# A change to a kernel

A Trainium2 kernel in raw Bass. Each change is traced through the code before it is run; then its result is given, and at the end why.

## The inputs

From the reference program:

~~~python
D_MODEL = 1024
BATCH = 1
SEQ = 256
DEPTH = 1
DEC_BATCH = 8
DEC_SEQ = 4
PAST_LEN = 2048
PAGE_SIZE = 128
N_META = 16
D_CONV = D_MODEL
CONV_W = 31
DN_HEADS = 8
DN_DK = 128
DN_DV = 128
DN_QK = DN_HEADS * DN_DK
DN_V = DN_HEADS * DN_DV
DN_QKV = 2 * DN_QK + DN_V
SHORT_W = 4
CHUNK = 64
O_GLU = 0
O_Q = O_GLU + 2 * D_CONV
O_K = O_Q + DN_QK
O_V = O_K + DN_QK
O_Z = O_V + DN_V
O_A = O_Z + DN_V
O_B = O_A + DN_HEADS
O_GATE = O_B + DN_HEADS
IN_COLS = O_GATE + 2 * D_MODEL
N_EXPERTS = 32
TOP_K = 4
D_FF = D_MODEL
SWIGLU_LIMIT = 7.0
SWIGLU_ALPHA = 1.702
MOE_BLOCK = 128
EPS = 1e-6
kernel_name = 'hybrid_conformer_gdn_moe_step'
_drawn_inputs = setup_inputs
def setup_inputs(seed: int = 0) -> dict:
    key = jax.random.key(seed)
    ks = jax.random.split(key, 32)
    f32 = jnp.float32
    nrm = lambda k, shape, s: jax.random.normal(k, shape, f32) * s
    dt = jnp.exp(jax.random.uniform(ks[12], (DEPTH, DN_HEADS), f32, np.log(1e-3), np.log(1e-1)))
    return {
        'x_prompt': nrm(ks[0], (BATCH, SEQ, D_MODEL), 1.0),
        'x_sample': nrm(ks[1], (DEC_BATCH, DEC_SEQ, D_MODEL), 1.0),
        'state_conf_conv': nrm(ks[2], (DEPTH, DEC_BATCH, CONV_W - 1, D_CONV), 0.5),
        'state_dn_conv': nrm(ks[3], (DEPTH, DEC_BATCH, SHORT_W - 1, DN_QKV), 1.0),
        'state_dn_S': nrm(ks[4], (DEPTH, DEC_BATCH, DN_HEADS, DN_DK, DN_DV), 0.5),
        'meta_tokens': nrm(ks[5], (N_META, D_MODEL), 1.0),
        'norm_mix': 1.0 + nrm(ks[6], (DEPTH, D_MODEL), 0.02),
        'w_in': nrm(ks[7], (DEPTH, D_MODEL, IN_COLS), D_MODEL ** -0.5),
        'w_conf_dw': nrm(ks[8], (DEPTH, CONV_W, D_CONV), CONV_W ** -0.5),
        'b_conf_dw': nrm(ks[9], (DEPTH, D_CONV), 0.02),
        'ln_conf_g': 1.0 + nrm(ks[10], (DEPTH, D_CONV), 0.02),
        'ln_conf_b': nrm(ks[11], (DEPTH, D_CONV), 0.02),
        'w_conf_out': nrm(ks[13], (DEPTH, D_CONV, D_MODEL), D_CONV ** -0.5),
        'b_conf_out': nrm(ks[14], (DEPTH, D_MODEL), 0.02),
        'w_dn_conv': nrm(ks[15], (DEPTH, SHORT_W, DN_QKV), SHORT_W ** -0.5),
        'dn_a_log': jnp.log(jax.random.uniform(ks[16], (DEPTH, DN_HEADS), f32, 1.0, 16.0)),
        'dn_dt_bias': dt + jnp.log(-jnp.expm1(-dt)),
        'dn_norm_w': 1.0 + nrm(ks[17], (DEPTH, DN_DV), 0.02),
        'w_dn_out': nrm(ks[18], (DEPTH, DN_V, D_MODEL), DN_V ** -0.5),
        'w_out': nrm(ks[19], (DEPTH, D_MODEL, D_MODEL), D_MODEL ** -0.5),
        'norm_ffn': 1.0 + nrm(ks[20], (DEPTH, D_MODEL), 0.02),
        'w_router': nrm(ks[21], (DEPTH, D_MODEL, N_EXPERTS), D_MODEL ** -0.5),
        'b_router': nrm(ks[22], (DEPTH, N_EXPERTS), 0.01),
        'w_up': nrm(ks[23], (DEPTH, N_EXPERTS, D_MODEL, 2 * D_FF), D_MODEL ** -0.5),
        'b_up': nrm(ks[24], (DEPTH, N_EXPERTS, 2 * D_FF), 0.02),
        'w_down': nrm(ks[25], (DEPTH, N_EXPERTS, D_FF, D_MODEL), D_FF ** -0.5),
        'b_down': nrm(ks[26], (DEPTH, N_EXPERTS, D_MODEL), 0.02),
        'norm_final': 1.0 + nrm(ks[27], (D_MODEL,), 0.02),
    }
def setup_inputs(seed=0):
    import zlib
    import numpy as np
    out = dict(_drawn_inputs(seed))
    spreads = {}
    factors = {'b_up': 5.39, 'b_down': 6.266, 'norm_final': 3.094}
    for name, (base, spread) in spreads.items():
        noise = np.random.default_rng([zlib.crc32(name.encode()), seed]).standard_normal(out[name].shape)
        drawn = base * np.exp(spread * noise) if base else spread * noise
        out[name] = __import__('jax').numpy.asarray(drawn.astype(out[name].dtype))
    for name, factor in factors.items():
        out[name] = (out[name] * factor).astype(out[name].dtype)
    return out
~~~

## The kernel

This version passes the check below. Parts that the changes do not touch are left out, as marked.

~~~python
import concourse.bass as bass
from concourse import mybir
from contextlib import ExitStack
import math
F32 = mybir.dt.float32
I32 = mybir.dt.int32
U32 = mybir.dt.uint32
ALU = mybir.AluOpType
ACT = mybir.ActivationFunctionType
AX = mybir.AxisListType
P = 128
D = 1024
KC = D // P
META = 16
SEQ = 256
NB, NS = 8, 4
PT = META + SEQ
T = PT + NB * NS
# ... lines 19 to 21 left out
SW = 4
SH = SW - 1
UW = CH + PT + NB * (CH + NS)
QW = SH + PT + NB * (SH + NS)
NE = 32
TOPK = 4
SL = 32
G = P // SL
W = D // G
XB = ((T - META) * TOPK - NE) // SL
# ... lines 32 to 34 left out
NMORE = -(-(T - META) // SL) - 1
# ... lines 36 to 48 left out
R_DW, R_NMIX, R_BDW, R_LNG, R_LNB, R_BCO, R_DN = 0, 31, 32, 33, 34, 35, 36
R_NF = R_DN + 3 * SW
NROWS = R_NF + 1
WRING = 4
A_UH = WRING * 2048
A_SQ = A_UH
A_XNT = A_UH + KC * UW
A_PRE = A_XNT + KC * T
A_XN = A_PRE + 8 * QW
A_PROW = A_XN + 3 * D
A_CH = A_PROW + D
A_KN = A_PRE + 8 * QW
A_QO = A_KN + KC * T
# ... lines 62 to 66 left out
ARENA = 24576
def steps(names):
    return {name: i + 1 for i, name in enumerate(names.split())}
PE_STEP = steps("spread sums rows u qk ktr vtr umtr zt1 v1 zt2 v2 zt3 v3 ks vnm sm qs vns os ot")
DVE_STEP = steps("gb sums dt_arg dt uu qk kd x0 x1 x2 x3 vmm s r o scaled out")
ACT_STEP = steps("packed exps dt vb zt1 zt2 zt3 oq vns root")
POOL_STEP = steps("const um kmask qmask0 um0 qmask um1 um2 um3 vm0 vm1")
def first(b):
    return isinstance(b, int) and b == 0
XROWS = [128, 128, 48]
# ... lines 77 to 82 stand in the diff
    return slice(128 * c, 128 * c + HROWS[c])
def build(nc, a):
    ctx = ExitStack()
    with ctx:
        def sb(name, shape, dt=F32):
            return ctx.enter_context(nc.sbuf_tensor(name, shape, dt))
        def sem(name):
            return ctx.enter_context(nc.semaphore(name))
        y_d = nc.dram_tensor("y_d", (NE * SL + P * XPAD, D), F32, kind="Internal").ap()
        arena = sb("arena", [P, ARENA])
        xrow = sb("xrow", [P, 3, D])
        acc = sb("acc", [P, KC, T])
        qkv = sb("qkv", [P, 24, T])
        zs = sb("zs", [P, H, T])
        gate = sb("gate", [P, 2 * KC, T])
        pcol = sb("pcol", [P, KC, NROWS])
        ident = sb("ident", [P, P])
        ones = sb("ones", [P, P])
# ... lines 101 to 137 left out
        credit = small(2)
        wring = arena[:, 0:WRING * 2048].rearrange("p (s k n) -> p s k n", s=WRING, k=KC)
        uh = arena[:, A_UH:A_XNT].rearrange("p (k n) -> p k n", k=KC)
        xnT = arena[:, A_XNT:A_PRE].rearrange("p (k n) -> p k n", k=KC)
# ... lines 142 to 147 stand in the diff
        dh = arena[:, A_DH:A_DH + 24 * 24].rearrange("p (k n) -> p k n", k=24)
        utail = arena[:, A_DH + 576:A_DH + 576 + KC * 62].rearrange("p (k n) -> p k n", k=KC)
        samp = temps[:, 3072:3072 + KC * NB * NS].rearrange("p (k n t) -> p k n t", k=KC, n=NB)
        qtail = temps[:, 4144:4144 + 24 * 32].rearrange("p (k n) -> p k n", k=24)
        uout = arena[0:62, A_QO + 1024:A_QO + 2048]
        qout = arena[:, A_PACK:A_PACK + 1024].rearrange("p (b n) -> p b n", b=2)
        def unit(n, w=1):
            if n < 5:
                return temps[:, n * 1024:(n + w) * 1024]
            return arena[:, A_UNIT + (n - 5) * 1024:A_UNIT + (n - 5 + w) * 1024]
        def heads(u, R):
            return u[:, 0:H * R].rearrange("p (h n) -> p h n", h=H)
# ... lines 160 to 163 left out
        s0 = arena[:, A_S0:A_S0 + 8192].rearrange("p (h n v) -> p h n v", h=H, n=NB)
        pack_off = [A_PACK]
        def pack(n, parts):
            v = arena[:, pack_off[0]:pack_off[0] + n * parts]
# ... lines 168 to 171 left out
        vmask = [arena[:, A_PACK + 1024 * g:A_PACK + 1024 * (g + 1)].rearrange("p (n v) -> p n v", n=NB) for g in range(2)]
# ... lines 173 to 195 left out
        def o_tok(c):
            return qkv[:, 16:24, h_cols(c)]
        proj = arena[:, A_PROJ:A_PROJ + 8192].rearrange("p (k n) -> p k n", k=KC)
        wout = arena[:, A_UNIT:A_UNIT + 8192].rearrange("p (k n) -> p k n", k=KC)
        sq = arena[:, A_SQ:A_SQ + KC * T].rearrange("p (k n) -> p k n", k=KC)
        mu = temps[:, 1024:1024 + T]
        rsc = temps[:, 1024 + T:1024 + 2 * T]
        sqh = [temps[:, T * i:T * (i + 1)] for i in range(3)]
        norms = [arena[:, o:o + KC * T].rearrange("p (k n) -> p k n", k=KC) for o in (A_UH, A_KN)]
# ... lines 205 to 227 left out
        def moe_q(n):
            v = qflat[:, moe_off[0]:moe_off[0] + n]
            moe_off[0] += n
            assert moe_off[0] <= 24 * T
# ... lines 232 to 240 left out
        ltr = moe_q(N2)
        tbase, selcol = moe_q(NT + 2), moe_q(NT + 1)
        gt = moe_q(N2)
        pgt = [moe_q(N2) for _ in range(LAST)]
# ... lines 245 to 247 left out
        wup = [arena[:, 2048 * k:2048 * (k + 1)] for k in range(KC)]
        wdn = [arena[:, A_PROJ + 1024 * k:A_PROJ + 1024 * (k + 1)] for k in range(KC)]
# ... lines 250 to 255 left out
        bank = [ctx.enter_context(nc.psum_tensor(f"bank{i}", [P, 512], F32)) for i in range(8)]
# ... lines 257 to 259 left out
        names = """y_zeroed x_in par_in small_in hist_in chist_in const_ready pool_chain dve_chain act_chain
            rstd_ready scales_ready job_done job_evac ab_done win_used win_bank_free u_ready
# ... lines 262 to 275 left out
        win_in = [sem(f"win_in{i}") for i in range(WRING)]
# ... lines 277 to 288 left out
        def tok2(v):
            return v[:, PT:T].rearrange("p (n t) -> p n t", n=NB)
        @block.sync
        def _(sp):
            for dst, src in ((xrow[:, 0, :], a["x_prompt"][0, 0:128, :]),
                             (xrow[:, 1, :], a["x_prompt"][0, 128:256, :]),
# ... lines 295 to 309 stand in the diff
                glu_load(pair)
            sp.dma_start(wab[:, :, :], w_in_v[:, :, O_A:O_GATE]).then_inc(s["small_in"], 16)
            sp.dma_start(alog, a["dn_a_log"].to_broadcast((P, H))).then_inc(s["small_in"], 16)
            sp.dma_start(dtb, a["dn_dt_bias"].to_broadcast((P, H))).then_inc(s["small_in"], 16)
# ... lines 314 to 316 left out
            def win_group(it, col0, weights=w_in_v, first_ring=False):
                for j in range(WRING):
                    sp.wait_ge(s["win_used"], 2 * (j // 2) + 6 if first_ring else WRING * it + j - (WRING - 1))
                    sp.dma_start(wring[:, j, :, :], weights[:, :, bass.ds(col0 + 256 * j, 256)]).then_inc(win_in[j], 16)
# ... lines 321 to 323 left out
            with sp.Fori(5, 7) as it:
                win_group(it, it * 1024 + (2 * D - 5 * 1024))
# ... lines 326 to 330 left out
            win_group(7, 4 * D)
            win_group(8, 0, a["w_conf_out"][0].rearrange("(k p) n -> p k n", p=P))
            sp.wait_ge(s["tail_evac"], 4)
            for b, q in ((0, 0), (0, 1), (0, 2), (0, 3), (1, 0), (1, 1)):
                cols = slice(2048 * b + 512 * q, 2048 * b + 512 * (q + 1))
# ... lines 336 to 342 stand in the diff
            sp.wait_ge(s["sn_done"], 4)
            sp.wait_ge(s["packed_pe"], PE_STEP["ot"])
            sp.dma_start(proj[:, :, :], a["w_dn_out"][0].rearrange("(k p) n -> p k n", p=P)).then_inc(s["projd_in"], 16)
# ... lines 346 to 352 left out
            sp.dma_start(nfin, a["norm_final"].rearrange("(a n) -> a n", a=1).to_broadcast((P, D))
# ... lines 354 to 382 left out
            for dst, src in ((a["y_prompt"][0, 0:128, :], xn2[:, 0, :]),
                             (a["y_prompt"][0, 128:256, :], xn2[:, 1, :]),
                             (a["y_sample"].rearrange("n t d -> (n t) d"), xn2[0:32, 2, :])):
                sp.dma_start(dst, src).then_inc(s["out_done"], 16)
            sp.wait_ge(s["out_done"], 48)
        @block.gpsimd
        def _(pool):
            n = [0]
            def then(ins):
                n[0] += 1
                ins.then_inc(s["pool_chain"], 1)
                pool.wait_ge(s["pool_chain"], n[0])
# ... lines 395 to 397 left out
            for v, c in ((ident, 0.0), (ones, 1.0), (causal, 1.0), (lmask, 0.0)):
# ... lines 399 to 401 left out
            nc.gpsimd.iota(iota_t, pattern=[[1, iota_t.shape[1]]], base=0, channel_multiplier=0,
# ... lines 403 to 406 left out
            then(nc.gpsimd.affine_select(out=ident[:], in_=ident[:], compare_op=ALU.not_equal, fill=1.0, base=0,
# ... lines 408 to 416 left out
            nc.gpsimd.tensor_tensor(strict[:], causal[:], ident[:], ALU.subtract)
# ... lines 418 to 420 left out
            pool.dma_start(y_d[NE * SL:NE * SL + P * XPAD, :].rearrange("(p a) n -> p a n", p=P),
                           gate[:, 0:4, :].rearrange("p k n -> p (k n)")[:, 0:D].unsqueeze(1).to_broadcast((P, XPAD, D))
                           ).then_inc(s["y_zeroed"], 16)
            pool.dma_start(a["cs"][0, :, 0:CH - NS, :], a["state_conf_conv"][0, :, NS:CH, :]
                           ).then_inc(s["sampleconf_out"], 16)
            u_samples = uh[:, :, CH + PT:UW].rearrange("p k (n t) -> p k n t", n=NB)
            conf_samples = acc[:, :, PT:T].rearrange("p k (n t) -> p k n t", n=NB)
# ... lines 428 to 434 stand in the diff
            nc.gpsimd.tensor_tensor(conf_samples, conf_samples, per_channel(R_BDW), ALU.add).then_inc(s["samp_chain"], 1)
            with pool.Fori(1, CW) as tap:
                pool.wait_ge(s["samp_chain"], tap * 2)
                nc.gpsimd.tensor_tensor(samp, u_samples[:, :, :, bass.ds(tap, NS)], per_channel(tap + R_DW), ALU.mult
# ... lines 439 to 443 left out
            nc.gpsimd.tensor_scalar(zs[:, :, TS], zs[:, :, TS], dnw, None, ALU.mult).then_inc(s["zs_ready"], 1)
# ... lines 445 to 452 left out
            blocks(same_m, META)
# ... lines 454 to 464 left out
            nc.gpsimd.tensor_copy(spread[:, 0, :].rearrange("p (h t) -> p h t", h=H),
                                  ident[0:48, 32:48].unsqueeze(1).to_broadcast((48, H, META)))
            nc.gpsimd.tensor_copy(spread[:, 1, :].rearrange("p (j t) -> p j t", j=4),
                                  ident[0:48, 0:32].unsqueeze(1).to_broadcast((48, 4, 32)))
# ... lines 469 to 487 left out
            def packed_level(lev):
                parts = slice(0, 3) if lev < 2 else slice(0, 1)
                if lev == 0:
                    pool.wait_ge(s["packed_dve"], DVE_STEP["uu"])
                    pool.wait_ge(s["packed_pe"], PE_STEP["rows"])
# ... lines 493 to 499 left out
            def token_masks(dst, src, n_heads):
                pool.wait_ge(s["packed_act"], ACT_STEP["packed"])
                nc.gpsimd.tensor_tensor(dst, src.rearrange("p (j t) -> p j t", t=32).unsqueeze(2).to_broadcast((P, n_heads, NB, 32)),
# ... lines 503 to 546 left out
            def selected(b):
                if not first(b):
# ... lines 549 to 606 left out
        def _(pe):
            mm = nc.tensor.matmul
            pe.wait_ge(s["const_ready"], 1)
            def turn_many(b, parts):
                for src, col in parts:
# ... lines 612 to 644 stand in the diff
            def win_round(it, steps=range(WRING), cols=slice(0, T)):
                for j in steps:
                    pe.wait_ge(s["win_bank_free"], it * WRING + (j + 1))
                    win_step(it, j, xnT, cols)
            def glu_round(it):
                for j in range(WRING):
# ... lines 651 to 656 stand in the diff
                    if n >= 4:
                        pe.wait_ge(s["l2_root"], n - 3)
                    mm(bank[4 + n % 4][:, 0:T], ones[:], sqh[n % 3], start=True, stop=True).then_inc(s["l2_sum"], 1)
            glu_round(0)
            history_turns()
            glu_round(1)
            with pe.Fori(2, 4) as it:
                win_round(it, cols=TS)
            pe.wait_ge(s["small_in"], 48)
            for c, (rows, cols) in enumerate((((0, 128), h_cols(0)), ((0, 128), h_cols(1)), ((0, 32), h_cols(2)),
                                              ((32, 48), slice(0, META)))):
                for k in range(KC):
                    last = mm(bank[6][rows[0]:rows[1], 16 * min(c, 2):16 * min(c, 2) + 16], xnT[:, k, cols], wab[:, k, :],
                              start=(k == 0), stop=(k == KC - 1), skip_group_check=True)
            last.then_inc(s["ab_done"], 1)
            win_round(4, range(0, 2), TS)
            pe.wait_ge(s["conf_done"], KC)
            pe.wait_ge(s["samp_chain"], 2 * CW)
            for k in range(KC):
                last = mm(bank[4][:, 0:T], ones[:], acc[:, k, :], start=(k == 0), stop=(k == KC - 1))
            last.then_inc(s["sum_done"], 1)
            win_round(4, range(2, WRING), TS)
            pe.wait_ge(s["squared"], 1)
            for k in range(KC):
                last = mm(bank[5][:, 0:T], ones[:], sq[:, k, :], start=(k == 0), stop=(k == KC - 1))
            last.then_inc(s["sum_done"], 1)
            pe.wait_ge(s["ab_ready"], 1)
            for g in range(2):
                for k in range(4 * g, 4 * g + 4):
                    last = nc.tensor.transpose(bank[6 + g][0:62, P * (k % 4):P * (k % 4 + 1)], utail[:, k, :], ident[:])
# ... lines 687 to 690 left out
            for j in range(WRING):
                pe.wait_ge(s["win_bank_free"], 7 * WRING + (j + 1))
                win_step(7, j, xnT)
                l2_sums(j)
            def turn_tails():
                pe.wait_ge(s["win_bank_free"], 34)
                for k in range(24):
                    b, r = divmod(k, 16)
                    q, i = divmod(r, 4)
                    last = mm(bank[5 + b][32 * q:32 * (q + 1), P * i:P * (i + 1)], qtail[:, k, :], ident[:], start=True, stop=True,
# ... lines 701 to 703 left out
            def conf_half(m):
                j, f = divmod(m, 2)
                if f == 0:
                    pe.wait_ge(win_in[j], 8 * 16 + 16)
# ... lines 708 to 712 left out
                for k in range(KC):
                    last = mm(bank[7][:, 0:N2], wring[:, j, k, P * f:P * (f + 1)], acc[:, k, TS],
                              start=(k == 0), stop=(k == KC - 1))
                last.then_inc(s["job_done"], 1)
            def packed(last):
                last.then_inc(s["packed_pe"], 1)
            def packed_spread():
                pe.wait_ge(s["packed_pool"], POOL_STEP["const"])
                pe.wait_ge(s["rates_ready"], 1)
                for i, (w, kind) in enumerate(((0, g_t), (0, lbeta), (1, g_t), (1, lbeta))):
# ... lines 723 to 730 left out
            def packed_rows():
                pe.wait_ge(s["packed_pool"], POOL_STEP["um"])
                pe.wait_ge(s["uq_evac"], 8)
                packed(mm(bank[6][:, 0:384], ones[:], um_p, start=True, stop=True))
            def packed_products():
# ... lines 736 to 744 left out
                for bk, src in ((bank[5], k_p), (bank[6], v_p)):
                    for i in range(3):
                        last = nc.tensor.transpose(bk[:, P * i:P * (i + 1)], src[:, i, :], ident[:])
                    packed(last)
            def packed_turn():
                pe.wait_ge(s["packed_pool"], POOL_STEP["um0"])
                for i in range(3):
                    last = nc.tensor.transpose(bank[7][:, P * i:P * (i + 1)], um_p[:, i, :], ident[:])
# ... lines 753 to 779 left out
            def meta_state():
                pe.wait_ge(s["packed_dve"], DVE_STEP["vmm"])
                for r in range(4):
                    rows = slice(32 * r, 32 * (r + 1))
                    last = mm(meta_bank[r][:, 0:2 * P], kd_p[rows, 0, :], vmeta[rows, :, :], start=True, stop=True)
# ... lines 785 to 801 left out
            def sample_states(r):
                g, half = divmod(r, 2)
# ... lines 804 to 806 left out
                for j in range(4):
                    rows = slice(32 * j, 32 * (j + 1))
# ... lines 809 to 818 left out
            for c in range(2):
# ... lines 820 to 831 left out
                mm(bank[0][:, 8:16], ones[:], g_t[:, c, :], start=True, stop=True).then_inc(s["small_mm"], 1)
# ... lines 833 to 980 left out
            def turn_h(c, ks, bk, ready):
                R = HROWS[c]
# ... lines 983 to 1037 left out
            def turn(src, dst, ready, n, done):
                pe.wait_ge(ready, n)
                for i in range(W // P):
                    last = nc.tensor.transpose(dst[:, P * i:P * (i + 1)], src[:, P * i:P * (i + 1)], ident[:])
                last.then_inc(done, 1)
            def up_bias(b):
                pe.wait_ge(s["sel_ready"], b + 1)
                if not first(b):
# ... lines 1046 to 1064 left out
            def down(b, ks, landed):
                pe.wait_ge(s["actt_ready"], b + 1)
                if not first(b):
# ... lines 1068 to 1076 left out
            def landed_for(b):
                if first(b):
# ... lines 1079 to 1090 left out
            def turn_gates():
                pe.wait_ge(s["mask_ready"], 2)
                for c in range(3):
                    last = nc.tensor.transpose(bank[5][:, n_cols(c)],
                                               gmat[0:HROWS[c], c, :, :].rearrange("p q n -> p (q n)"),
                                               ident[0:HROWS[c], 0:HROWS[c]])
                last.then_inc(s["pgt_done"], 1)
            def turn_choice(i):
# ... lines 1099 to 1103 left out
                for c in range(3):
                    last = nc.tensor.transpose(bank[3][:, n_cols(c)],
                                               pg4[i][0:HROWS[c], c, :, :].rearrange("p q n -> p (q n)"),
                                               ident[0:HROWS[c], 0:HROWS[c]])
                last.then_inc(s["pgt_done"], 1)
            def combine(i, c, y_count, out):
# ... lines 1110 to 1112 left out
                R = HROWS[c]
                if i == 0:
                    for q in range(G):
                        rows = slice(NE * q, NE * (q + 1))
                        mm(out[q][0:R, :], gt[rows, n_cols(c)], bdn[rows, :], start=True, stop=False,
                           skip_group_check=True)
                for q in range(G):
                    rows = slice(SL * q, SL * (q + 1))
                    last = mm(out[q][0:R, :], pgt[i][rows, n_cols(c)], ysb[rows, :],
# ... lines 1122 to 1177 left out
        def _(act):
            fn = nc.scalar.activation
            n = [0]
            def then(ins):
# ... lines 1182 to 1195 stand in the diff
                fn(rstd[0:R, c:c + 1], ss[0:R, c:c + 1], ACT.Sqrt, bias=c_eps[0:R], scale=1.0 / D).then_inc(s["rstd_ready"], 1)
            fn(credit[:, 0:1], c_one, ACT.Copy).then_inc(s["win_bank_free"], 1)
            fn(credit[:, 1:2], c_one, ACT.Copy).then_inc(s["win_bank_free"], 1)
# ... lines 1199 to 1212 stand in the diff
                if it:
                    history_copies()
                for j in range(WRING):
                    act.wait_ge(s["win_used"], it * WRING + (j + 1))
# ... lines 1217 to 1221 left out
                    fn(acc[:, bass.ds(k, 1), :], bg[:, 0:T].unsqueeze(1), ACT.Sigmoid).then_inc(s["win_bank_free"], 1)
# ... lines 1223 to 1225 left out
            def qkv_copies(it, steps=range(WRING)):
                for j in steps:
                    act.wait_ge(s["win_used"], it * WRING + (5 * WRING + j + 1))
                    for f in range(2):
                        src = bank[2 * (j % 2) + f]
                        k = it * 8 + (2 * j + f)
                        fn(pre[:, 2 * j + f, SH:SH + PT], src[:, 0:PT], ACT.Copy)
                        fn(pre[:, 2 * j + f, SH + PT:QW].rearrange("p (n t) -> p n t", n=NB)[:, :, SH:SH + NS],
                           tok2(src), ACT.Copy).then_inc(s["qkv_copied"], 1)
                        fn(qtail[:, bass.ds(k, 1), 0:SH], src[:, PT - SH:PT].unsqueeze(1), ACT.Copy)
                        last = fn(qtail[:, bass.ds(k, 1), SH:SH + NB * SH].rearrange("p a (n t) -> p (a n) t", n=NB),
                                  tok2(src)[:, :, NS - SH:NS], ACT.Copy)
# ... lines 1238 to 1241 left out
            for j in range(WRING):
                act.wait_ge(s["win_used"], 2 * WRING + j + 1)
                for f in range(2):
                    last = fn(zs[:, 2 * j + f, TS], bank[2 * (j % 2) + f][:, 0:N2], ACT.Silu)
                last.then_inc(s["win_bank_free"], 1)
            def gate_round(it, steps=range(WRING)):
                for j in steps:
                    act.wait_ge(s["win_used"], (3 + it) * WRING + j + 1)
                    last = fn(gate[:, it * 8 + 2 * j, TS], bank[2 * (j % 2)][:, 0:N2], ACT.Sigmoid)
                    last = fn(gate[:, it * 8 + 2 * j + 1, TS], bank[2 * (j % 2) + 1][:, 0:N2], ACT.Sigmoid)
# ... lines 1252 to 1267 left out
            then(fn(rsc, bank[5][:, 0:T], ACT.Ln, bias=c_eps, scale=1.0 / D))
            fn(rsc, rsc, ACT.Exp, scale=-0.5).then_inc(s["ln_std"], 1)
            act.wait_ge(s["scaled"], 1)
            for k in range(KC):
                fn(acc[:, k, :], acc[:, k, :], ACT.Silu, bias=pcol[:, k, R_LNB:R_LNB + 1],
                   scale=pcol[:, k, R_LNG:R_LNG + 1]).then_inc(s["conf_act"], 1)
# ... lines 1274 to 1276 left out
            for j in range(WRING):
                qkv_copies(V_ROUND, (j,))
                for i in range(4 * j, 4 * j + 4):
                    act.wait_ge(s["l2_sum"], i + 1)
                    fn(norms[i // 8][:, i % 8, :], bank[4 + i % 4][:, 0:T], ACT.Ln, bias=c_epsq if i < H else c_eps,
# ... lines 1282 to 1287 left out
            def packed_copies():
                act.wait_ge(s["tail_out"], 16 * (NB + 1))
                act.wait_ge(s["l2_scaled"], 16)
                for dst, first_head in ((k_p, H), (v_p, 2 * H)):
                    fn(dst[:, 0, :].rearrange("p (h t) -> p h t", h=H), qkv[:, first_head:first_head + H, 0:META], ACT.Copy)
                for dst, first_head in ((k_p[:, 1:3, :], H), (v_p[:, 1:3, :], 2 * H), (q_p, 0)):
                    last = fn(dst.rearrange("p g (j t) -> p (g j) t", j=4), qkv[:, first_head:first_head + H, h_cols(2)],
                              ACT.Copy)
                packed(last)
            def packed_exps():
                act.wait_ge(s["packed_dve"], DVE_STEP["sums"])
                fn(ex_p, sums_p[:, 0:6], ACT.Exp)
                act.wait_ge(s["packed_pe"], PE_STEP["rows"])
# ... lines 1301 to 1325 left out
            def output_roots(c, src):
                for h in range(H):
                    last = fn(square[:, h, :], src(h), ACT.Square, accum_out=o_ss[:, 8 * c + h:8 * c + h + 1])
# ... lines 1329 to 1388 left out
            def row_root(c, h_count):
                R = HROWS[c]
                act.wait_ge(s["h_ready"], h_count)
                then(fn(xn2[0:R, c, :], xrow[0:R, c, :], ACT.Square, accum_out=ss[0:R, c:c + 1]))
                fn(rstd[0:R, c:c + 1], ss[0:R, c:c + 1], ACT.Sqrt, bias=c_eps[0:R], scale=1.0 / D
                   ).then_inc(s["row_rstd"], 1)
            def scale_rows(i, c):
                act.wait_ge(s["rinv_ready"], i + 1)
                fn(xn2[0:HROWS[c], c, :], xrow[0:HROWS[c], c, :], ACT.Copy, scale=rstd[0:HROWS[c], c:c + 1]
# ... lines 1398 to 1445 left out
            for i in range(LAST):
# ... lines 1447 to 1450 left out
                fn(pgt[i], bank[3][:, 0:N2], ACT.Copy).then_inc(s["pgt_ready"], 1)
# ... lines 1452 to 1457 left out
            for c in range(3):
                R = HROWS[c]
                act.wait_ge(s["comb_added"], G * (3 * (LAST - 1) + c + 1))
                then(fn(xn2[0:R, c, :], xrow[0:R, c, :], ACT.Square, accum_out=ss[0:R, c:c + 1]))
                fn(rstd[0:R, c:c + 1], ss[0:R, c:c + 1], ACT.Sqrt, bias=c_eps[0:R], scale=1.0 / D
                   ).then_inc(s["row_rstd"], 1)
        @block.vector
        def _(dve):
            v = nc.vector
            n = [0]
            def then(ins):
                n[0] += 1
                ins.then_inc(s["dve_chain"], 1)
                dve.wait_ge(s["dve_chain"], n[0])
            stt = v.scalar_tensor_tensor
            for k in range(KC):
                v.memset(uh[:, k, 0:CH], 0.0)
            for k in range(8):
                v.memset(pre[:, k, 0:SH], 0.0)
# ... lines 1477 to 1502 stand in the diff
                n_parts = len(chunks[0]) - 1
                for tap in range(n_taps):
                    for part in range(n_parts):
                        for i, chunk in enumerate(chunks):
                            weight, (out, src) = chunk[0], chunk[1 + part]
                            if tap == 0:
                                last = v.tensor_scalar(out, src(tap), weight(tap), bias[i] if bias else None, ALU.mult,
                                                       *([ALU.add] if bias else []))
                            else:
                                dve.wait_ge(s["conv_chain"], base + (2 * n_parts * (tap - 1) + 2 * part + i + 1))
                                last = stt(out, src(tap), weight(tap), out, ALU.mult, ALU.add)
# ... lines 1514 to 1518 left out
            with dve.Fori(0, KC // 2) as it:
                pair = []
                for i in range(2):
# ... lines 1522 to 1526 left out
                    v.tensor_tensor(us, us, acc[:, bass.ds(k, 1), PT:T].rearrange("p a (n t) -> p (a n) t", n=NB), ALU.mult
                                    ).then_inc(s["u_ready"], 1)
                    src = uh[:, bass.ds(k, 1), :]
                    pair.append((lambda tap, k=k: one(pcol[:, bass.ds(k, 1), R_DW + tap:R_DW + tap + 1]),
                                 (one(acc[:, bass.ds(k, 1), 0:PT]), lambda tap, src=src: one(src[:, :, tap:tap + PT]))))
                dve.wait_ge(s["u_ready"], it * 2 + 2)
                taps(CW, pair, it * CLINKS, s["conf_done"],
                     [one(pcol[:, bass.ds(it * 2 + i, 1), R_BDW:R_BDW + 1]) for i in range(2)])
            dve.wait_ge(s["ab_done"], 1)
            for c in range(3):
                R = XROWS[c]
                last = v.tensor_copy(abt[0:R, c, :], bank[6][0:R, 16 * c:16 * c + 16])
# ... lines 1539 to 1545 left out
            then(v.tensor_scalar(mu, bank[4][:, 0:T], 1.0 / D, None, ALU.mult))
            v.tensor_tensor(acc[:, :, :], acc[:, :, :], mu.unsqueeze(1).to_broadcast((P, KC, T)), ALU.subtract
                            ).then_inc(s["centered"], 1)
            dve.wait_ge(s["ln_std"], 1)
            v.tensor_tensor(acc[:, :, :], acc[:, :, :], rsc.unsqueeze(1).to_broadcast((P, KC, T)), ALU.mult
# ... lines 1551 to 1555 left out
            stt(g_t, g_t, -1.0, alog.unsqueeze(1).to_broadcast((P, 3, H)), ALU.mult, ALU.mult).then_inc(s["rates_ready"], 1)
# ... lines 1557 to 1561 left out
            def short_conv(it, j):
                pair = []
                base = it * (4 * QLINKS) + (QBASE + j // 2 * QLINKS)
                for i in (j, j + 1):
# ... lines 1566 to 1571 left out
                    pair.append((lambda tap, i=i: pcol[:, i, bass.ds(it + (R_DN + 3 * tap), 1)],
                                 (one(dst[:, :, 0:PT]), lambda tap, i=i: pre[:, i, tap:tap + PT]),
                                 (dst[:, :, PT:T].rearrange("p a (n t) -> p (a n) t", n=NB),
                                  lambda tap, hist=hist: hist[:, :, tap:tap + NS])))
                dve.wait_ge(s["conv_chain"], base + 2)
                taps(SW, pair, base + 2, s["conv_ready"])
            def l2_scale(i):
# ... lines 1579 to 1585 stand in the diff
            for j in range(0, 8, 2):
# ... lines 1587 to 1593 stand in the diff
                dve.wait_ge(s["tail_t_done"], 3)
                v.tensor_copy(qout[:, 0, :], bank[5][:, :]).then_inc(s["tail_evac"], 1)
                dve.wait_ge(s["tail_t_done"], 4)
                v.tensor_copy(qout[0:64, 1, :], bank[6][0:64, :]).then_inc(s["tail_evac"], 1)
# ... lines 1598 to 1618 left out
            def packed_decay():
                dve.wait_ge(s["packed_pe"], PE_STEP["rows"])
# ... lines 1621 to 1637 left out
            def packed_start():
                dve.wait_ge(s["packed_pe"], PE_STEP["umtr"])
                eye = ident[:].unsqueeze(1).to_broadcast((P, 3, P))
# ... lines 1641 to 1660 left out
            def sample_residuals():
# ... lines 1662 to 1664 left out
                for g in range(2):
                    last = stt(vb_p[:, 1 + g, :], bank[7][:, P * g:P * (g + 1)], nbe_p[:, 1 + g:2 + g], vb_p[:, 1 + g, :],
# ... lines 1667 to 1676 left out
            def sample_turned():
                dve.wait_ge(s["packed_pe"], PE_STEP["ot"])
                dve.wait_ge(s["zs_ready"], 1)
                v.tensor_tensor(qkv[:, 0:H, h_cols(2)], bank[7][:, 0:2 * P].rearrange("p (h t) -> p h t", h=H),
                                zs[:, :, h_cols(2)], ALU.mult).then_inc(s["o_ready"], 1)
            def add_states(r):
                g, half = divmod(r, 2)
                dve.wait_ge(s["sn_done"], r + 1)
                for j in range(4):
                    for n in range(4 * half, 4 * half + 4):
                        h = 4 * g + j
                        last = stt(s0[:, h, n, :], s0[:, h, n, :], dec_s[:, NB * h + n:NB * h + n + 1],
                                   bank[4 + j][:, P * (n % 4):P * (n % 4 + 1)], ALU.mult, ALU.add)
                last.then_inc(s["s_added"], 1)
            def scale_outputs(c, src):
# ... lines 1692 to 1694 left out
                for g in range(2):
                    last = v.tensor_tensor(o_tok(c)[:, 4 * g:4 * g + 4, :], src(g),
                                           w[:, 4 * g:4 * g + 4].unsqueeze(2).to_broadcast((P, 4, P)), ALU.mult)
                last.then_inc(s["o_scaled"], 1)
            def finish_outputs(c, banks):
                for g in range(2):
                    dve.wait_ge(s["ot_done"], 2 * c + g + 1)
                    v.tensor_tensor(qkv[:, 4 * g:4 * g + 4, h_cols(c)], four(banks[g]), zs[:, 4 * g:4 * g + 4, h_cols(c)],
# ... lines 1703 to 1705 left out
            for c in range(2):
                tt = h_cols(c)
                dt, eg, uu, qk, x, xt, qe, um = (heads(w, P) for w in (u_dt, u_eg, u_u, u_qk, u_x, u_xt, u_qe, u_um))
                kd, vb, vn = (heads(w, P) for w in (u_kd, u_vb, u_kb))
                eye = ident[:].unsqueeze(1)
# ... lines 1711 to 1720 left out
                for g in range(2):
                    dve.wait_ge(s["eg_ready"], 2 * c + g + 1)
                    for h in range(4 * g, 4 * g + 4):
                        last = stt(dt[:, h, :], bank[1 + g][:, P * (h % 4):P * (h % 4 + 1)], gcb[:, h:h + 1], neg[:],
# ... lines 1725 to 1810 left out
            for m in range(KC):
                dve.wait_ge(s["y_mm_done"], m + 1)
                then(v.tensor_tensor(gate[:, KC + m, TS], bank[m % 2][:, 0:N2], gate[:, KC + m, TS], ALU.mult))
                v.tensor_tensor(gate[:, m, TS], gate[:, m, TS], gate[:, KC + m, TS], ALU.add).then_inc(s["y_mm_evac"], 1)
# ... lines 1815 to 1855 left out
            for c in range(3):
                R = HROWS[c]
# ... lines 1858 to 1941 left out
            def activate(b, turned):
# ... lines 1943 to 1951 left out
                stt(hgl, hl, 1.0, hg, ALU.add, ALU.mult).then_inc(s["hid_read"], 1)
# ... lines 1953 to 1970 left out
            v.tensor_copy(gt, bank[5][:, 0:N2]).then_inc(s["mask_ready"], 1)
# ... lines 1972 to 1985 left out
            def add_fetched(c):
                R = HROWS[c]
# ... lines 1988 to 2019 left out
            for c in range(3):
                R = HROWS[c]
# ... lines 2022 to 2041 left out
    for name, shape in _OUTS.items():
# ... lines 2043 to 2046 left out
~~~

## The check

Each version is built for the chip and then run in the instruction-level simulator with its race detector on. The run must end, and the outputs must be finite and agree with the reference within bounds. A version can fail by a data race, a semaphore race, a deadlock, NaN or inf, wrong values, a read of memory that it has not written, or a refusal by the build. The simulator fills memory that was never written with NaN and refuses most reads of bytes that still belong to an earlier tile. The race detector takes semaphore waits and drains, with what follows from them, as order. Queue order serves between TensorE's matmuls and transposes, except in the row-tile case below; on another engine it does not order a compute instruction's write after an earlier compute instruction's read, whatever the distance. It also counts as data races, when nothing orders them, two engines on one PSUM bank and 32-partition quadrant, reads included; two matmuls from different row tiles of one tiling mode into one bank and quadrant; and two Pool instructions in which different Q7 cores both read or both write the same 16 partitions, the cores being counted from each operand's start partition. A wait on an engine's compute instruction covers its earlier compute instructions. Most reads of SBUF or PSUM bytes last written under another tensor's name are refused, padding included.

## Change 1, to the kernel above

~~~diff
--- before.py
+++ after.py
@@ -77,6 +77,7 @@
 HROWS = [128, 128, T - PT]
 TS = slice(META, T)
 N2 = T - META
+T2 = T + META
 def h_cols(c):
     return slice(META + 128 * c, META + 128 * c + HROWS[c])
 def n_cols(c):
@@ -142,6 +143,9 @@
         pre = arena[:, A_PRE:A_XN].rearrange("p (k n) -> p k n", k=8)
         scales = arena[:, A_XN:A_XN + 3 * P].rearrange("p (c n) -> p c n", c=3)
         squares = arena[:, A_XN + 3 * P:A_XN + 3 * P + 2 * D].rearrange("p (c n) -> p c n", c=2)
+        rs_row = arena[:, A_XN + 3 * P + 2 * D:A_XN + 3 * P + 2 * D + T]
+        nrow = arena[0:KC, A_PROW - 2 * P:A_PROW - P]
+        ncol = arena[:, A_PROW - P:A_PROW - P + KC]
         prow = arena[0:NROWS, A_PROW:A_CH]
         chrow = arena[0:120, A_CH:A_CH + 2 * D].rearrange("p (c n) -> p c n", c=2)
         dhrow = temps[0:24, 0:3072]
@@ -295,15 +299,21 @@
                              (xrow[0:32, 2, :], a["x_sample"].rearrange("n t d -> (n t) d")),
                              (xrow[32:48, 2, :], a["meta_tokens"])):
                 sp.dma_start(dst, src).then_inc(s["x_in"], 16)
+            sp.dma_start(nrow, a["norm_mix"].rearrange("a (k n) -> (a k) n", k=KC)).then_inc(s["x_in"], 16)
             def glu_load(pair):
                 for j, col in enumerate((256 * pair, D + 256 * pair)):
                     slot = 2 * (pair % 2) + j
                     sp.dma_start(wring[:, slot, :, :], w_in_v[:, :, col:col + 256]).then_inc(win_in[slot], 16)
             glu_load(0)
+            for r, src in ((R_DW, a["w_conf_dw"][0]), (R_NMIX, a["norm_mix"]), (R_BDW, a["b_conf_dw"]),
+                           (R_LNG, a["ln_conf_g"]), (R_LNB, a["ln_conf_b"]), (R_BCO, a["b_conf_out"]),
+                           (R_DN, a["w_dn_conv"][0].rearrange("t (a n) -> (t a) n", a=3)),
+                           (R_NF, a["norm_ffn"])):
+                sp.dma_start(prow[r:r + src.shape[0], :], src).then_inc(s["par_in"], 16)
+            glu_load(1)
             for t in range(2):
                 sp.dma_start(chrow[:, t, :], a["state_conf_conv"][0, 4 * t:4 * t + 4].rearrange("n t d -> (n t) d")
                              ).then_inc(s["chist_in"], 16)
-            glu_load(1)
             sp.dma_start(dhrow, a["state_dn_conv"][0].rearrange("n t d -> (n t) d")).then_inc(s["hist_in"], 16)
             for pair in (2, 3):
                 sp.wait_ge(s["win_used"], 2 * (pair - 1))
@@ -336,7 +346,7 @@
                 sp.dma_start(a["dp"][0, 0][:, cols], qout[32 * q:32 * q + SH, b, :]).then_inc(s["qkv_tail_out"], 16)
                 sp.dma_start(a["ds"][0].rearrange("n t d -> (n t) d")[:, cols], qout[32 * q + SH:32 * q + 27, b, :]
                              ).then_inc(s["qkv_tail_out"], 16)
-            sp.wait_ge(s["job_done"], 13 + KC)
+            sp.wait_ge(s["job_done"], 9 + KC)
             for h in range(H):
                 sp.dma_start(s0[:, h, :, :], a["state_dn_S"][0, :, h].rearrange("n k v -> k n v")
                              ).then_inc(s["s0_in"], 16)
@@ -428,7 +438,7 @@
             def per_channel(row):
                 return pcol[:, :, bass.ds(row, 1)].unsqueeze(3).to_broadcast((P, KC, NB, NS))
             pool.wait_ge(s["u_ready"], KC)
-            pool.wait_ge(s["job_evac"], 11)
+            pool.wait_ge(s["job_evac"], 13)
             nc.gpsimd.tensor_tensor(conf_samples, u_samples[:, :, :, 0:NS], per_channel(R_DW), ALU.mult
                                     ).then_inc(s["samp_chain"], 1)
             pool.wait_ge(s["samp_chain"], 1)
@@ -612,33 +622,39 @@
                     k, m = src.shape
                     last = nc.tensor.transpose(b[0:m, col:col + k], src, ident[0:k, 0:k])
                 last.then_inc(s["job_done"], 1)
-            pe.wait_ge(s["par_in"], 128)
-            turn_many(bank[0], [(prow[:, P * k:P * (k + 1)], NROWS * k) for k in range(KC)])
+            pe.wait_ge(s["x_in"], 16 * 5)
+            nc.tensor.transpose(bank[3][:, T2:T2 + KC], nrow, ident[0:KC, 0:KC])
             for c in range(3):
+                R = XROWS[c]
+                for k in range(KC):
+                    last = nc.tensor.transpose(bank[k][:, META + P * c:META + P * c + R], xrow[0:R, c, P * k:P * (k + 1)],
+                                               ident[0:R, 0:R])
+            last.then_inc(s["job_done"], 1)
+            for c in range(3):
+                R = XROWS[c]
                 pe.wait_ge(s["scales_ready"], c + 1)
-                R = XROWS[c]
-                for g in range(2):
-                    for k in range(4 * g, 4 * g + 4):
-                        last = mm(bank[1 + 2 * c + g][:, R * (k % 4):R * (k % 4 + 1)], xrow[0:R, c, P * k:P * (k + 1)],
-                                  scales[0:R, c, 0:R], start=True, stop=True)
-                    last.then_inc(s["job_done"], 1)
-            pe.wait_ge(s["job_evac"], 7)
+                last = mm(bank[c][:, T2:T2 + R], ones[0:R, :], scales[0:R, c, 0:R], start=True, stop=True)
+            last.then_inc(s["job_done"], 1)
+            def param_turns():
+                pe.wait_ge(s["par_in"], 128)
+                turn_many(bank[4], [(prow[:, P * k:P * (k + 1)], NROWS * k) for k in range(KC)])
             def history_turns():
                 pe.wait_ge(s["chist_in"], 32)
+                pe.wait_ge(s["job_evac"], KC + 1)
                 for t in range(2):
                     for g in range(2):
                         turn_many(bank[4 + 2 * t + g],
                                   [(chrow[:, t, P * k:P * (k + 1)], 120 * (k % 4)) for k in range(4 * g, 4 * g + 4)])
                 pe.wait_ge(s["hist_in"], 16)
                 for g in range(2):
-                    pe.wait_ge(s["job_evac"], 8 + g)
+                    pe.wait_ge(s["job_evac"], KC + 2 + g)
                     turn_many(bank[4 + g], [(dhrow[:, P * k:P * (k + 1)], 24 * (k % 12)) for k in range(12 * g, 12 * g + 12)])
             def win_step(it, j, rhs, cols=slice(0, T), halves=None):
-                for slot in (halves or ((j, 0),))[::1]:
-                    pe.wait_ge(win_in[slot[0]], it * 16 + 16)
-                halves = halves or ((j, 0), (j, 1))
-                for f, (slot, half) in enumerate(halves):
+                for f, (slot, half) in enumerate(halves or ((j, 0), (j, 1))):
+                    pe.wait_ge(win_in[slot], it * 16 + 16)
                     for k in range(KC):
+                        if first(it) and j == 0 and f == 0:
+                            pe.wait_ge(s["job_evac"], k + 1)
                         last = mm(bank[2 * (j % 2) + f][:, 0:cols.stop - cols.start], wring[:, slot, k, P * half:P * (half + 1)],
                                   rhs[:, k, cols], start=(k == 0), stop=(k == KC - 1))
                 last.then_inc(s["win_used"], 1)
@@ -651,6 +667,8 @@
                     pe.wait_ge(s["win_bank_free"], it * WRING + (j + 1))
                     pair = 2 * (j // 2)
                     win_step(it, j, xnT, halves=((pair, j % 2), (pair + 1, j % 2)))
+                    if it == 0 and j == 0:
+                        param_turns()
             def l2_sums(step):
                 for n in range(4 * step, 4 * step + 4):
                     pe.wait_ge(s["l2_sq"], n + 1)
@@ -1182,14 +1200,9 @@
                 n[0] += 1
                 ins.then_inc(s["act_chain"], 1)
                 act.wait_ge(s["act_chain"], n[0])
-            for r, src in ((R_DW, a["w_conf_dw"][0]), (R_NMIX, a["norm_mix"]), (R_BDW, a["b_conf_dw"]),
-                           (R_LNG, a["ln_conf_g"]), (R_LNB, a["ln_conf_b"]), (R_BCO, a["b_conf_out"]),
-                           (R_DN, a["w_dn_conv"][0].rearrange("t (a n) -> (t a) n", a=3)),
-                           (R_NF, a["norm_ffn"])):
-                act.dma_start(prow[r:r + src.shape[0], :], src).then_inc(s["par_in"], 16)
             act.wait_ge(s["const_ready"], 1)
             fn(wait_scratch, c_one, ACT.Sqrt)
-            act.wait_ge(s["x_in"], 64)
+            act.wait_ge(s["x_in"], 16 * 5)
             for c in range(3):
                 R = XROWS[c]
                 then(fn(squares[0:R, c % 2, :], xrow[0:R, c, :], ACT.Square, accum_out=ss[0:R, c:c + 1]))
@@ -1199,14 +1212,14 @@
             def history_copies():
                 for t in range(2):
                     for g in range(2):
-                        act.wait_ge(s["job_done"], 8 + 2 * t + g)
+                        act.wait_ge(s["job_done"], 4 + 2 * t + g)
                         for k in range(4 * g, 4 * g + 4):
                             last = fn(sample_u(k)[:, 4 * t:4 * t + 4, 0:CH],
                                       bank[4 + 2 * t + g][:, 120 * (k % 4):120 * (k % 4 + 1)].rearrange("p (n t) -> p n t", n=4),
                                       ACT.Copy)
                         last.then_inc(s["job_evac"], 1)
                 for g in range(2):
-                    act.wait_ge(s["job_done"], 12 + g)
+                    act.wait_ge(s["job_done"], 8 + g)
                     fn(dh[:, 12 * g:12 * g + 12, :], bank[4 + g][:, 0:288].rearrange("p (k n) -> p k n", k=12), ACT.Copy
                        ).then_inc(s["job_evac"], 1)
             for it in range(2):
@@ -1477,26 +1490,25 @@
             v.memset(qtail, 0.0)
             then(v.memset(abt, 0.0))
             dve.wait_ge(s["job_done"], 1)
-            v.tensor_copy(pcol[:, :, :], bank[0][:, 0:KC * NROWS].rearrange("p (k n) -> p k n", k=KC)
-                          ).then_inc(s["job_evac"], 1)
-            dve.wait_ge(s["job_evac"], 1)
+            v.tensor_copy(ncol, bank[3][:, T2:T2 + KC])
             for c in range(3):
                 R = XROWS[c]
                 dve.wait_ge(s["rstd_ready"], c + 1)
                 then(v.reciprocal(rstd[0:R, c:c + 1], rstd[0:R, c:c + 1]))
                 v.tensor_scalar(scales[0:R, c, :], ident[0:R, :], rstd[0:R, c:c + 1], None, ALU.mult).then_inc(s["scales_ready"], 1)
+            dve.wait_ge(s["job_done"], 2)
             for c in range(3):
-                for g in range(2):
-                    j = 1 + 2 * c + g
-                    R = XROWS[c]
-                    dve.wait_ge(s["job_done"], j + 1)
-                    src = bank[j][:, 0:4 * R].rearrange("p (k n) -> p k n", k=4)
-                    for rows, cols in (((0, 128), h_cols(c)),) if c < 2 else (((0, 32), h_cols(2)), ((32, 48), slice(0, META))):
-                        n_rows = rows[1] - rows[0]
-                        last = v.tensor_tensor(xnT[:, 4 * g:4 * g + 4, cols], src[:, :, rows[0]:rows[1]],
-                                               pcol[:, 4 * g:4 * g + 4, R_NMIX:R_NMIX + 1].to_broadcast((P, 4, n_rows)),
-                                               ALU.mult)
-                    last.then_inc(s["job_evac"], 1)
+                R = XROWS[c]
+                last = v.tensor_copy(rs_row[:, P * c:P * c + R], bank[c][:, T2:T2 + R])
+            then(last)
+            for k in range(KC):
+                stt(xnT[:, k, 0:META], bank[k][:, T:T2], ncol[:, k:k + 1], rs_row[:, N2:T], ALU.mult, ALU.mult)
+                stt(xnT[:, k, TS], bank[k][:, TS], ncol[:, k:k + 1], rs_row[:, 0:N2], ALU.mult, ALU.mult
+                    ).then_inc(s["job_evac"], 1)
+            dve.wait_ge(s["job_done"], 3)
+            v.tensor_copy(pcol[:, :, :], bank[4][:, 0:KC * NROWS].rearrange("p (k n) -> p k n", k=KC)
+                          ).then_inc(s["job_evac"], 1)
+            dve.wait_ge(s["job_evac"], KC + 1)
             def one(v4):
                 return v4.rearrange("p a n -> p (a n)")
             def taps(n_taps, chunks, base, last_sem, bias=None):
@@ -1579,7 +1591,7 @@
                 dve.wait_ge(s["l2_inv"], 2 - i)
                 w = qkv[:, 8 * i:8 * i + 8, :]
                 v.tensor_tensor(w, w, norms[i], ALU.mult).then_inc(s["l2_scaled"], 8)
-            dve.wait_ge(s["job_evac"], 13)
+            dve.wait_ge(s["job_evac"], 15)
             with dve.Fori(0, 2) as it:
                 for j in range(0, 8, 2):
                     short_conv(it, j)
@@ -1587,7 +1599,7 @@
                 short_conv(V_ROUND, j)
             def conf_evac(*ms):
                 for m in ms:
-                    dve.wait_ge(s["job_done"], 13 + m + 1)
+                    dve.wait_ge(s["job_done"], 9 + m + 1)
                     stt(gate[:, m, TS], bank[7][:, 0:N2], pcol[:, m, R_BCO:R_BCO + 1], gate[:, m, TS],
                         ALU.add, ALU.mult).then_inc(s["conf_mm_evac"], 1)
             def tails_out():
~~~

### Trace

1. The hunks in diff order.
 - `T2 = T + META` = 320.
 - New arena views `rs_row`, `nrow`, `ncol`.
 - SP: a fifth `x_in` DMA. The `prow` loads move from ACT to SP between `glu_load(0)` and `glu_load(1)`.
 - SP: `job_done` 13+KC becomes 9+KC. Pool: `job_evac` 11 becomes 13.
 - PE: raw transposes of `xrow` into banks 0-7, three ones·scales products at column T2, and `param_turns` into bank 4. `history_turns` gets new counts. `win_step` waits per slot and per k.
 - ACT: `x_in` 80, `job_done` 4 and 8.
 - DVE: `ncol`, `rs_row` and `stt` into `xnT`; `pcol` is copied later; 13 becomes 15 and 9+m+1.

2. Arena addresses. UW = 30+272+8·34 = 574, so A_XNT = 8192+4592 = 12784. A_PRE = 12784+8·304 = 15216, and QW = 3+272+56 = 331, so A_XN = 17864. A_PROW = 20936 and A_CH = 21960. `scales` is 17864-18248, `squares` 18248-20296, `rs_row` 20296-20600, `nrow` 20680-20808 and `ncol` 20808-20816. None overlap; `prow` begins at 20936. The printed memsets hit `uh`, `pre` (up to 17864), `qtail` and `abt`, so none touch the new views.

3. Are `nrow` and `xrow` loaded before PE reads them? There are four xrow DMAs and one nrow DMA, 5·16 = 80. PE waits `16 * 5`, and so does ACT. 80 is the full total, so no partial fill can meet either wait. Any other `x_in` wait lies outside the printed lines.

4. Column layout. `META + P*c` gives c=0: 16-144, c=1: 144-272, c=2: 272-320. Rows 0-31 of c=2 are samples at 272-304, and rows 32-47 are meta at 304-320, which is `T:T2`. The scale products sit at 320-448 in banks 0 and 1 and 320-368 in bank 2, inside 512 columns. `rs_row[:, P*c:...]` puts prompt scales at 0-256, samples at 256-288 and meta at 288-304. The readers use `rs_row[:, N2:T]` = 288-304 with `bank[k][:, T:T2]`, and 0-288 with `bank[k][:, TS]` = 16-304. Both pairs have equal widths, 16 and 288, and refer to the right tokens. Bank columns 0-16 are not read.

5. Values. `ones[0:R,:].T @ scales[0:R,c,0:R]`, with a diagonal right operand, gives rstd of token j in column j on all 128 partitions. `nrow` is (k, n), its transpose is [128, 8], and `ncol[:, k]` is norm_mix[128k+p]. The product x·norm·rstd is what the removed code formed. `start=True` at T2 clears written bits only, not the transposed data: the Trainium skill's PSUM page says first_mm clears bits over a zone, not data. Nothing accumulates onto those columns.

6. Could PE and DVE meet on a bank in the prologue? `job_done` 1 comes on the 24th x transpose and covers the nrow transpose. DVE then reads bank 3, while PE's next writes are banks 0, 1 and 2 only. DVE reads banks 0-2 after `job_done` 2, set on the third product. PE's next write is bank 0 in `win_step(0, 0)`, behind `pe.wait_ge(s["job_evac"], k + 1)`. At k=0 it needs 1, which follows both `stt` reads of bank 0 and the earlier `rs_row` copy. While PE accumulates k=1 into bank 0, DVE reads bank 2 or later. At k=7 it needs 8; only then does f=1 write bank 1. j=1 writes banks 2 and 3, already drained. No bank is shared.

7. Row tiles: every new transpose and product starts at partition 0 (K = 8, 128 or 48), so no two different row positions of one mode write the same bank.

8. DVE chains. `ncol` is written without its own wait, but the `then(v.reciprocal...)` waits that follow cover earlier DVE instructions. `then(last)` covers all three `rs_row` copies before the `stt`. Each `stt` takes one PSUM input (the bank) and SBUF for the other, which the VectorE rule allows. The META write precedes the incremented TS write, so k+1 covers both halves of `xnT[:, k]`.

9. `first(it)`: `glu_round(0)` passes int 0, and the condition adds j==0 and f==0. Every other call has it≥1 or a register, so it is skipped. Later reads of xnT by PE follow the wait for 8.

10. Weight waits: previously all slots up front, now `pe.wait_ge(win_in[slot], it * 16 + 16)` before each half. For j=0: slots 0, 1; for j=2: slots 2, 3. Each half reads only the slot just waited on. With `halves=None`, the same wait repeats harmlessly.

11. `param_turns`: `par_in` gets 8·16 = 128 from SP, issued before any `win_used` wait on SP, so no cycle. NROWS = 49, and 8·49 = 392 columns fit bank 4. DVE's `stt` on bank 4 is over since PE waited for 8. `job_done` becomes 3, DVE copies `pcol`, and `job_evac` becomes 9. DVE's own wait for 9 precedes the conv taps.

12. Does anything overwrite `prow` now that it is read later, after `win_used` 1? The ACT glu lines printed write `acc` and credits. `dh` is written after `job_done` 8, hence after the param turns. `utail` must hold the product that DVE forms after its `pcol` copy; its write and A_DH are left out, so nothing is claimed beyond that.

13. History counts. PE waits `job_evac` 9 before banks 4-7, which frees bank 4 from the pcol read. Turns give `job_done` 4, 5, 6, 7; ACT waits 4+2t+g, the same values. ACT raises `job_evac` to 10, 11, 12, 13. PE's second part waits 10 (bank 4 read) and 11 (bank 5 read), giving `job_done` 8 and 9; ACT waits 8+g and raises to 14, 15. Pool needs the sample history: 13. DVE needs dh: 15. Both agree.

14. Could mixed increments meet a `job_evac` wait? ACT's first increment needs `job_done` 4, which needs PE past `job_evac` 9. So counts 1-9 are all DVE's and 10-15 all ACT's.

15. `conf_half`: base is 3+4+2 = 9, so m=0 gives 10 = 9+0+1 and m=7 gives 17 = SP's 9+KC. Formerly 1+6+4+2 = 13, consistent with the removed constants.

16. Removed waits: PE's `job_evac` 7 is replaced by the per-k waits plus KC+1. ACT's own DMAs carried no wait. `ones` is now read early on PE, behind `const_ready`; Pool's memset of it is in the group before the `affine_select`, and the increment itself is not printed.

17. Nothing found fails. The riskiest new access is PE writing bank 0 while DVE still drains banks 1-7, closed by `pe.wait_ge(s["job_evac"], k + 1)`. What remains is unseen waits or overlaps in left-out lines. The forecast is a pass.

Verdict before the run: it passes the check (chance of passing: 88 in 100).

### Result

The version passed the check. It also gave the right result on a Trainium2 chip.

## Why change 1 passed

A near version failed with a data race:

~~~text
PsumBankConflict: PSUM bank conflict (core 0): PE WRITE(bank0) and the earlier PE WRITE(bank0) both use PSUM bank 0, partitions 0-31, and nothing orders them: the earlier instruction is PE instruction #18 and engine PE is only synchronized with PE instructions through #0. PSUM collision: two Tensor Engine matmuls from different row tiles (stationary operands at SBUF partitions 0 and 32, tiling mode 32x128) write the same PSUM bank quadrant (partitions 0-127 and 0-127) without ordering. The PE array runs different row tiles of one tiling mode concurrently; on trn2 this is NRT error 1004 (PSUM_COLLISION) at 4 or more fp32 columns per matmul and silently wrong sums at 1-2 columns.
[cut]
~~~

From that version to this one:

~~~diff
--- before.py
+++ after.py
@@ -78,4 +78,5 @@
 TS = slice(META, T)
 N2 = T - META
+T2 = T + META
 def h_cols(c):
     return slice(META + 128 * c, META + 128 * c + HROWS[c])
@@ -623,16 +624,15 @@
                 last.then_inc(s["job_done"], 1)
             pe.wait_ge(s["x_in"], 16 * 5)
-            nc.tensor.transpose(bank[3][:, T:T + KC], nrow, ident[0:KC, 0:KC])
-            for c, (rows, cols) in enumerate((((0, 128), h_cols(0)), ((0, 128), h_cols(1)), ((0, 32), h_cols(2)),
-                                              ((32, 48), slice(0, META)))):
-                rows = slice(*rows)
+            nc.tensor.transpose(bank[3][:, T2:T2 + KC], nrow, ident[0:KC, 0:KC])
+            for c in range(3):
+                R = XROWS[c]
                 for k in range(KC):
-                    last = mm(bank[k][:, cols], xrow[rows, min(c, 2), P * k:P * (k + 1)], ident[rows, rows],
-                              start=True, stop=True)
+                    last = nc.tensor.transpose(bank[k][:, META + P * c:META + P * c + R], xrow[0:R, c, P * k:P * (k + 1)],
+                                               ident[0:R, 0:R])
             last.then_inc(s["job_done"], 1)
             for c in range(3):
                 R = XROWS[c]
                 pe.wait_ge(s["scales_ready"], c + 1)
-                last = mm(bank[c][:, T:T + R], ones[0:R, :], scales[0:R, c, 0:R], start=True, stop=True)
+                last = mm(bank[c][:, T2:T2 + R], ones[0:R, :], scales[0:R, c, 0:R], start=True, stop=True)
             last.then_inc(s["job_done"], 1)
             def param_turns():
@@ -1491,5 +1491,5 @@
             then(v.memset(abt, 0.0))
             dve.wait_ge(s["job_done"], 1)
-            v.tensor_copy(ncol, bank[3][:, T:T + KC])
+            v.tensor_copy(ncol, bank[3][:, T2:T2 + KC])
             for c in range(3):
                 R = XROWS[c]
@@ -1498,10 +1498,12 @@
                 v.tensor_scalar(scales[0:R, c, :], ident[0:R, :], rstd[0:R, c:c + 1], None, ALU.mult).then_inc(s["scales_ready"], 1)
             dve.wait_ge(s["job_done"], 2)
-            for c in range(2):
-                v.tensor_copy(rs_row[:, h_cols(c)], bank[c][:, T:T + XROWS[c]])
-            v.tensor_copy(rs_row[:, h_cols(2)], bank[2][:, T:T + 32])
-            then(v.tensor_copy(rs_row[:, 0:META], bank[2][:, T + 32:T + 48]))
+            for c in range(3):
+                R = XROWS[c]
+                last = v.tensor_copy(rs_row[:, P * c:P * c + R], bank[c][:, T2:T2 + R])
+            then(last)
             for k in range(KC):
-                stt(xnT[:, k, :], bank[k][:, 0:T], ncol[:, k:k + 1], rs_row, ALU.mult, ALU.mult).then_inc(s["job_evac"], 1)
+                stt(xnT[:, k, 0:META], bank[k][:, T:T2], ncol[:, k:k + 1], rs_row[:, N2:T], ALU.mult, ALU.mult)
+                stt(xnT[:, k, TS], bank[k][:, TS], ncol[:, k:k + 1], rs_row[:, 0:N2], ALU.mult, ALU.mult
+                    ).then_inc(s["job_evac"], 1)
             dve.wait_ge(s["job_done"], 3)
             v.tensor_copy(pcol[:, :, :], bank[4][:, 0:KC * NROWS].rearrange("p (k n) -> p k n", k=KC)
~~~

The new prologue could most easily have broken where the meta tokens, rows 32-47 of `xrow[:, 2, :]`, go into the same banks as everything else. The near version turned them separately. With `((0, 32), h_cols(2))` and `((32, 48), slice(0, META))` it issued matmuls whose stationary operands start at partitions 0 and 32, both into `bank[k]`. Its run stops on that in bank 0: "different row tiles (stationary operands at SBUF partitions 0 and 32, tiling mode 32x128)". The earlier access is PE #18, likely the k = 0 matmul on rows 0-31.

This version turns all 48 rows in one transpose from partition 0, `xrow[0:R, c, ...]` with `ident[0:R, 0:R]`, so no second row tile exists. The meta columns therefore follow the samples, at `T:T2`. That is why the scales and `ncol` move to `T2`, and why DVE splits each bank into two `stt`.

The deciding rule stands in the message and in the Trainium skill's PSUM page: different row tiles of one tiling mode may not write one bank and quadrant unordered, and queue order does not serve there. The other handover, DVE's drain of the banks against `win_step`, is kept by `pe.wait_ge(s["job_evac"], k + 1)`.

The trace in hindsight. The forecast was right. Step 7 decided it: "every new transpose and product starts at partition 0 (K = 8, 128 or 48)" is exactly the property that the near version lacked. Steps 4 and 6 close the token layout and the bank handover. Step 17 ranked the DVE drain as riskiest, whereas the near run broke on row tiles, which step 7 had closed. Steps 12 and 16 leaned on left-out lines, the place of `utail` and the `const_ready` increment; the pass settles both for the simulator, and the right result on the chip gives no sign against them.

To carry over. When a block of fewer than 128 rows is split by partition range into matmuls of one tiling mode that write the same PSUM bank and quadrant, check each stationary operand's start partition: starts at 0 and 32 are different row tiles, and PE queue order does not order their writes.
